# Gated linear recurrence, convolution and MLP blocks over 640 tokens

A Trainium2 kernel in Tile, and a series of changes to it. Each change is traced through the code, then its result is given.

Activations lie with channels on partitions and the 640 tokens (128 prompt, 512 sample) along the free dimension. `fetch` loads weight blocks, splits each into a high and a low `float32r` part, and `unit_k` sums three products into a PSUM tile. For each head, `linear` projects q, v and gates while `scan_slot` runs the previous head's stages, which build scores in `hs.s`, states in `hs.st` and the head output in `o_all`. `o_squares` and `out_head` normalise each head, and later phases run the MLP, convolution and norms with background steps taken from `bg`. Semaphores and slots follow from tile accesses: tag `mm` and tag `sc` have three PSUM slots each, and tag `ax` has two.

## The inputs

The reference program's inputs, by name, type and shape:

~~~text
x_prompt: float32 [1, 128, 1024]
x_sample: float32 [1, 512, 1024]
c: float32 [1, 1024]
state_hgrn: float32 [1, 1, 2, 8, 128, 128]
c_ctx: float32 [1024]
w_mod: float32 [2, 1024, 6144]
b_mod: float32 [2, 6144]
norm_mix: float32 [2, 1024]
norm_mlp: float32 [2, 1024]
hgrn_w_in: float32 [1, 1024, 5120]
hgrn_lb_fwd: float32 [1, 1024]
hgrn_lb_bwd: float32 [1, 1024]
hgrn_g_norm: float32 [1, 1024]
hgrn_w_out: float32 [1, 1024, 1024]
conv_w_pw1: float32 [1, 1024, 2048]
conv_w_dw: float32 [1, 31, 1024]
conv_b_dw: float32 [1, 1024]
conv_ln_g: float32 [1, 1024]
conv_ln_b: float32 [1, 1024]
conv_w_pw2: float32 [1, 1024, 1024]
mlp_w1: float32 [2, 1024, 4096]
mlp_w2: float32 [2, 4096, 1024]
final_norm: float32 [1024]
~~~

## The kernel

This version passes the check below.

~~~python
from contextlib import ExitStack
import numpy as np
import concourse.bass as bass
import concourse.tile as tile
from concourse import mybir
from concourse._compat import with_exitstack
F32 = mybir.dt.float32
F32R = mybir.dt.float32r
U8 = mybir.dt.uint8
AF = mybir.ActivationFunctionType
ALU = mybir.AluOpType
PSUM = bass.MemoryType.PSUM
P = 128
D = 1024
KT = D // P
NCTX = 128
NLAT = 512
NT = NCTX + NLAT
HALF = NT // 2
NTILE = NT // P
HEADS = 8
GRID_W = 64
CONV_K = 31
PAD = CONV_K // 2
EPS = 1e-6
K_MAX = float(np.float32(1.0 - 1e-6))
UW = 3 * PAD + NT
YW = NT + PAD
LEVELS = (1, 2, 4, 8, 16, 32, 64)
SB = 32
NMASK = LEVELS.index(SB)
VEC = {}
_n = 0
for _name, _w in (("c", 16), ("b_mod", 96), ("norm_mix", 16), ("norm_mlp", 16), ("g_norm", 8), ("lb", 16),
                  ("b_dw", 8), ("ln_g", 8), ("ln_b", 8), ("final_norm", 8), ("w_dw", 8 * CONV_K)):
    VEC[_name] = slice(_n, _n + _w)
    _n += _w
NVEC = _n
HW = 336
CUT = 304
CA = 5
TM0 = True
ND = (1, 3, 5, 7)
ND0 = (0, 2, 4, 6)
CB = 6
COLS = (((0, HALF), (HALF, NT)), ((0, CUT), (CUT, NT)))
def segs(lo, hi):
    r = []
    if lo < NCTX:
        r.append((0, lo, min(hi, NCTX)))
    if hi > NCTX:
        r.append((1, max(lo, NCTX), hi))
    return r
def ap(t, off, dims):
    b = t[:]
    return bass.AP(tensor=b.tensor, offset=b.offset + off, ap=[list(b.ap[0])] + [list(d) for d in dims])
@with_exitstack
def hybrid_step(ctx: ExitStack, tc: tile.TileContext, xt, vec, pos, masks, ident_in, state, c_rows, w_mod0, w_modt,
                w_in, w_out, w_pw1, w_pw2, w_mlp, y, new_state):
    nc = tc.nc
    act, dve, pe, pool, sync = nc.scalar, nc.vector, nc.tensor, nc.gpsimd, nc.sync
    const = ctx.enter_context(tc.tile_pool(name="const", bufs=1))
    raw = ctx.enter_context(tc.tile_pool(name="raw", bufs=4))
    wpool = ctx.enter_context(tc.tile_pool(name="wpool", bufs=5))
    hpool = ctx.enter_context(tc.tile_pool(name="hpool", bufs=KT))
    mmp = ctx.enter_context(tc.tile_pool(name="mmp", bufs=3, space=PSUM))
    scp = ctx.enter_context(tc.tile_pool(name="scp", bufs=3, space=PSUM))
    axp = ctx.enter_context(tc.tile_pool(name="axp", bufs=2, space=PSUM))
    vt = const.tile([P, NVEC], F32, name="vt")
    pe_t = const.tile([P, 4, 8 + GRID_W], F32, name="pe_t")
    sync.dma_start(pe_t[:], pos)
    ident = const.tile([P, P], F32, name="ident")
    mask = const.tile([P, NMASK, SB], U8, name="mask")
    ones = const.tile([P, P], F32, name="ones")
    pool.memset(ones[:], 1.0)
    eps = const.tile([P, 2], F32, name="eps")
    pool.memset(eps[:, 0:1], EPS)
    pool.memset(eps[:, 1:2], EPS * P)
    def v(name):
        return vt[:, VEC[name]]
    mod = const.tile([P, 2, 48, 2], F32, name="mod")
    amod = const.tile([P, 2, 2, KT, 2], F32, name="amod")
    def mod_done(layer, j, src):
        bm = ap(vt, VEC["b_mod"].start + layer * 48 + j * 16, [[4, 4], [1, 4], [0, 2]])
        dst = ap(mod, (layer * 48 + j * 16) * 2, [[8, 4], [2, 4], [1, 2]])
        dve.tensor_tensor(dst, src, bm, ALU.add)
        for which in range(2):
            if j != (0, 2)[which]:
                continue
            base = (layer * 48 + (8, 32)[which]) * 2
            nw = VEC[("norm_mix", "norm_mlp")[which]].start + layer * 8
            dve.scalar_tensor_tensor(
                amod[:, layer, which].rearrange("p k s -> p (k s)"), ap(mod, base, [[1, 16]]), 1.0,
                ap(vt, nw, [[1, 8], [0, 2]]), ALU.add, ALU.mult)
    def mod_steps(cbs, raw_m, scratch, layer, j0, wm):
        for s in range(2):
            cr = raw.tile([P, D], F32, tag="rw", name="cr")
            sync.dma_start(cr[:], c_rows[s:s + 1].partition_broadcast(P))
            act.activation(cbs[:, s], cr[:], AF.Sigmoid)
            dve.tensor_tensor(cbs[:, s], cbs[:, s], cr[:], ALU.mult)
        box = {}
        def step(i, s):
            if s == 0:
                box["w"] = wm()
                sync.dma_start(box["w"][:], w_modt[layer * 32 + i - 16 * (1 - layer)])
            tc.keep_in_program_order(dve.scalar_tensor_tensor(
                scratch, box["w"][:], 1.0, cbs[:, s], ALU.mult, ALU.mult, accum_out=raw_m[:, i, s:s + 1]))
            if s == 1 and i % 16 == 15:
                mod_done(layer, i // 16, ap(raw_m, (i - 15) * 2, [[8, 4], [2, 4], [1, 2]]))
        return [lambda i=i, q=q: step(i, q) for i in range(16 * j0, 48) for q in range(2)]
    def mvec(layer, chunk, m, s):
        return mod[:, layer, chunk * 8 + m, s:s + 1]
    MLP = [[[w_mlp[l, c, u] for u in range(16)] for c in range(4)] for l in range(2)]
    PW1 = [w_pw1[u] for u in range(16)]
    PW2 = [w_pw2[u] for u in range(8)]
    plan = [w_in[u] for u in range(40)] + [w_out[u] for u in range(8)] * 2
    plan += MLP[0][0]
    both_n = len(plan)
    plan += MLP[0][1] + MLP[0][2] + MLP[0][3]
    busy = len(plan)
    plan += MLP[0][1][:CA] + PW1 + MLP[0][1][CA:] + MLP[0][2] + MLP[0][3] + PW2 + PW1
    plan += MLP[1][0] + MLP[1][1] + MLP[1][2] + PW2
    calm = len(plan)
    plan += MLP[1][3][:CB] + MLP[1][0] + MLP[1][1] + MLP[1][2] + MLP[1][3][:CB] + MLP[1][3][CB:]
    split_w = []
    pos_w = [0]
    def fetch(upto):
        while len(split_w) < min(upto, len(plan)):
            i = len(split_w)
            rw = raw.tile([P, KT, P], F32, tag="rw", name="rw")
            sync.dma_start(rw[:], plan[i])
            wh = wpool.tile([P, KT, P], F32R, tag="wh", name="wh")
            wl = wpool.tile([P, KT, P], F32R, tag="wl", name="wl")
            act.copy(wh[:], rw[:])
            eng = pool if i in (0, 2) or 40 <= i < both_n or busy <= i < calm or (both_n <= i < busy and i % 2) else dve
            step = KT // 4 if eng is pool else KT
            for k in range(0, KT, step):
                eng.tensor_tensor(wl[:, k:k + step], rw[:, k:k + step], wh[:, k:k + step].bitcast(F32), ALU.subtract)
            split_w.append((wh, wl))
    def split(src, hi, lo, eng=dve):
        act.copy(hi, src)
        eng.tensor_tensor(lo, src, hi.bitcast(F32), ALU.subtract)
    def new_act(tag):
        w = {"a": HALF, "b": HW}[tag]
        return [(hpool.tile([P, w], F32R, tag=tag + "h", name=tag + "h"),
                 hpool.tile([P, w], F32R, tag=tag + "l", name=tag + "l")) for _ in range(KT)]
    def unit_k(ps, w, acts, k, n, pin=None):
        wh, wl = w
        hi, lo = acts[k]
        first = pe.matmul(ps[:, :n], wh[:, k, :], hi[:, :n], start=k == 0, stop=False)
        if pin:
            pin(first, 0)
        pe.matmul(ps[:, :n], wl[:, k, :], hi[:, :n], start=False, stop=False)
        pe.matmul(ps[:, :n], wh[:, k, :], lo[:, :n], start=False, stop=k == KT - 1)
    def half_unit(w, acts, n):
        ps = mmp.tile([P, 512], F32, tag="mm", name="ps_mm")
        for k in range(KT):
            unit_k(ps, w, acts, k, n)
        return ps[:, :n]
    bg = []
    budget = [0.0, 2.4]
    def between():
        budget[0] += budget[1]
        while bg and budget[0] > 0:
            c, f = bg.pop(0)
            budget[0] -= c
            f()
        if not bg:
            budget[0] = 0.0
    def drain(mark=None):
        while bg:
            if mark is not None and mark not in bg:
                break
            bg.pop(0)[1]()
    def linear(n, acts, evac, cols, group=8, after=between, u0=0, done=None):
        first = pos_w[0]
        pos_w[0] += n
        for g0 in range(0, n, group):
            us = range(g0, min(g0 + group, n))
            for half in cols:
                lo, hi = cols[half]
                for u in us:
                    fetch(first + u + 3)
                    evac(u0 + u, half, lo, hi, half_unit(split_w[first + u], acts[half], hi - lo))
                    after()
                if done and g0 + group >= n:
                    done(half)
    def inv_rms(tp, acc, n, by_token):
        ps = axp.tile([P, 512], F32, tag="ax", name="ps_n")
        if not by_token:
            pe.matmul(ps[:, :n], ones[:], acc, start=True, stop=True)
            rs = tp.tile([P, HW], F32, tag="rs", name="rs")
            act.activation(rs[:, :n], ps[:, :n], AF.Sqrt, bias=eps[:, 0:1], scale=1.0 / D)
            dve.reciprocal(rs[:, :n], rs[:, :n])
            return rs[:, :n]
        c = n // 4
        rc = tp.tile([P, 4], F32, tag="rc", name="rc", bufs=2)
        for i in range(4):
            pe.matmul(ps[:c, 508 + i:509 + i], acc[:, i * c:(i + 1) * c], ones[:, 0:1], start=True, stop=True)
        act.activation(rc[:c], ps[:c, 508:512], AF.Sqrt, bias=eps[:c, 0:1], scale=1.0 / D)
        dve.reciprocal(rc[:c], rc[:c])
        for i in range(4):
            pe.matmul(ps[:, i * c:(i + 1) * c], rc[:c, i:i + 1].broadcast_to([c, P]), ident[:c, :c],
                      start=True, stop=True)
        return ps[:, :n]
    def rms_stat(tp, xs, n, by_token=False):
        box = {}
        def sq(k):
            if k == 0:
                box["acc"] = tp.tile([P, HW], F32, tag="nacc", name="nacc", bufs=2)
                act.activation(box["acc"][:, :n], xs(0), AF.Square)
            else:
                t = tp.tile([P, HW], F32, tag="nsq", name="nsq", bufs=2)
                act.activation(t[:, :n], xs(k), AF.Square)
                dve.tensor_tensor(box["acc"][:, :n], box["acc"][:, :n], t[:, :n], ALU.add)
        def fin():
            box["rs"] = inv_rms(tp, box["acc"][:, :n], n, by_token)
        return box, [(0.45, lambda k=k: sq(k)) for k in range(KT)] + [(0.3 if by_token else 2.1, fin)]
    def modulate(t, layer, which, k, lo, hi, eng=act):
        for s, a, b in segs(lo, hi):
            r, sc, bi = t[:, a - lo:b - lo], amod[:, layer, which, k, s:s + 1], mvec(layer, 3 * which, k, s)
            if eng is act:
                act.activation(r, r, AF.Identity, bias=bi, scale=sc)
            else:
                eng.tensor_scalar(r, r, sc, bi, ALU.mult, ALU.add)
    def norm_steps(tp, x, layer, which, acts, lo, hi, by_token, on_dve):
        n = hi - lo
        box, steps = rms_stat(tp, lambda k: x[:, k, lo:hi], n, by_token)
        def apply(k):
            t = tp.tile([P, HW], F32, tag="nt", name="nt", bufs=2)
            dve.tensor_tensor(t[:, :n], x[:, k, lo:hi], box["rs"], ALU.mult)
            modulate(t, layer, which, k, lo, hi, dve if k in on_dve else act)
            split(t[:, :n], acts[k][0][:, :n], acts[k][1][:, :n])
        return steps + [(0.85, lambda k=k: apply(k)) for k in range(KT)]
    def residual(x, layer, chunk):
        def evac(u, half, lo, hi, ps):
            for s, a, b in segs(lo, hi):
                dve.scalar_tensor_tensor(x[:, u, a:b], ps[:, a - lo:b - lo], mvec(layer, chunk, u, s),
                                         x[:, u, a:b], ALU.mult, ALU.add)
        return evac
    def load_x(x, engs):
        for k in range(KT):
            sync.dma_start(x[:, k], xt[:, k])
            if k < 4:
                src = ap(pe_t, k * (8 + GRID_W), [[1, 8], [0, GRID_W]])
            else:
                src = ap(pe_t, (k - 4) * (8 + GRID_W) + 8, [[0, 8], [1, GRID_W]])
            xs = x[:, k, NCTX:].rearrange("p (r c) -> p r c", c=GRID_W)
            engs[k % len(engs)].tensor_tensor(xs, xs, src, ALU.add)
    both = {0: COLS[0][0], 1: COLS[0][1]}
    h = {0: new_act("a"), 1: new_act("b")}
    first_ps = [[(mmp, "mm"), (scp, "sc")][half][0].tile([P, 512], F32, tag=("mm", "sc")[half], name=f"ps_f{half}")
                for half in (0, 1) for _ in range(3)]
    with tc.tile_pool(name="start", bufs=1) as st:
        x0 = st.tile([P, KT, NT], F32, name="x0")
        cs = st.tile([P, KT, 32], F32, name="cs")
        pool.memset(cs[:], 0.0)
        csg = st.tile([P, 16], F32, name="csg")
        n0 = VEC["lb"].start
        sync.dma_start(vt[:, :n0], vec[:, :n0])
        act.activation(csg[:], v("c"), AF.Sigmoid)
        dve.tensor_tensor(cs[:, :, 0:2], v("c").rearrange("p (k s) -> p k s", s=2),
                          csg[:].rearrange("p (k s) -> p k s", s=2), ALU.mult)
        load_x(x0, (pool, dve))
        sync.dma_start(ident[:], ident_in)
        sel4 = st.tile([P, 2], F32, name="sel4")
        dve.tensor_tensor(sel4[:], ident[:, 0:2], ident[:, 32:34], ALU.add)
        dve.tensor_tensor(sel4[:], sel4[:], ident[:, 64:66], ALU.add)
        dve.tensor_tensor(sel4[:], sel4[:], ident[:, 96:98], ALU.add)
        rs = st.tile([P, NT], F32, name="rs0")
        act.activation(rs[:, 0:16], csg[:], AF.Sqrt)
        acc = [st.tile([P, NT], F32, name=f"acc{i}") for i in range(2)]
        for k in range(KT):
            if k % 4 == 0:
                act.activation(acc[k // 4][:], x0[:, k], AF.Square)
            else:
                t = st.tile([P, NT], F32, tag="sq0", name="sq0", bufs=4)
                act.activation(t[:], x0[:, k], AF.Square)
                dve.tensor_tensor(acc[k // 4][:], acc[k // 4][:], t[:], ALU.add)
        wmb = {}
        def first_load(m0, m1):
            wmb[m0] = st.tile([P, 2, 2, KT, P], F32, tag="wmb", name="wmb", bufs=3)
            for m in range(m0, m1):
                sync.dma_start(wmb[m0][:, m - m0], w_mod0[m])
        def first_mods(m0, m1):
            wm, n = wmb[m0], m1 - m0
            ps = axp.tile([P, 512], F32, tag="ax", name="ps_m0")
            w = n * 2 * P
            for k in range(KT):
                g = k % 4
                pin(pe.matmul(ps[32 * g:32 * g + 32, :w], cs[:, k, :], wm[:, :n, :, k, :], start=k < 4, stop=k >= 4), k)
            row = st.tile([P, 512], F32, tag="row0", name="row0", bufs=2)
            act.copy(row[:, :w], ps[:, :w])
            wmb[m0] = row
        def first_vecs(m0, m1):
            row, n = wmb[m0], m1 - m0
            pt = axp.tile([P, 8], F32, tag="ax", name="pt_m0")
            for i in range(2 * n):
                pin(pe.matmul(pt[:, 2 * i:2 * i + 2], row[:, i * P:(i + 1) * P], sel4[:], start=True, stop=True), i)
            dve.tensor_tensor(ap(mod, m0 * 2, [[2, n], [16, 2], [1, 2]]), ap(pt, 0, [[4, n], [2, 2], [1, 2]]),
                              ap(vt, VEC["b_mod"].start + m0, [[1, n], [8, 2], [0, 2]]), ALU.add)
            dve.scalar_tensor_tensor(ap(amod, m0 * 2, [[1, 2 * n]]), ap(mod, (8 + m0) * 2, [[1, 2 * n]]), 1.0,
                                     ap(vt, VEC["norm_mix"].start + m0, [[1, n], [0, 2]]), ALU.add, ALU.mult)
        rc = st.tile([P, NTILE], F32, name="rc")
        def first_sums(j):
            if j == 0:
                wmb["s"] = axp.tile([P, 512], F32, tag="ax", name="ps_s0")
            ps = wmb["s"][:, 8 * j:8 * j + NTILE]
            for i in range(NTILE):
                pin(pe.matmul(ps[:, i:i + 1], acc[j][:, i * P:(i + 1) * P], ones[:, 0:1], start=True, stop=True), i)
            if j == 0:
                act.copy(rc[:], ps)
            else:
                dve.tensor_tensor(rc[:], ps, rc[:], ALU.add)
                act.activation(rc[:], rc[:], AF.Sqrt, bias=eps[:, 0:1], scale=1.0 / D)
                dve.reciprocal(rc[:], rc[:])
        def first_rms(i0, i1):
            ps = axp.tile([P, 512], F32, tag="ax", name="ps_r0")
            for i in range(i0, i1):
                pin(pe.matmul(ps[:, (i - i0) * P:(i - i0 + 1) * P], rc[:, i:i + 1].broadcast_to([P, P]), ident[:],
                              start=True, stop=True), i - i0)
            dve.tensor_copy(rs[:, i0 * P:i1 * P], ps[:, :(i1 - i0) * P])
        def first_norm(k0, k1):
            for k in range(k0, k1):
                pin(dve.tensor_tensor(x0[:, k], x0[:, k], rs[:], ALU.mult), int(k > 4))
                modulate(x0[:, k], 0, 0, k, 0, NT, dve)
                for half, (lo, hi) in enumerate(COLS[0]):
                    split(x0[:, k, lo:hi], h[half][k][0][:, :HALF], h[half][k][1][:, :HALF], (dve, pool)[half])
        def first_units(k, halves=(0, 1)):
            for half in halves:
                for u in range(3):
                    unit_k(first_ps[3 * half + u], split_w[u], h[half], k, HALF, pin)
        def pin(ins, i):
            if i == 0:
                tc.keep_in_program_order(ins)
        BLOCKS = ((0, 1), (1, 2), (2, 4), (4, 6), (6, 8))
        ORDER = "L0 F3 L1 W38 S0 W1 M0 S1 W2 R0 P0 R1 W6 N0 L2 M1 W2 P1 N1 L3 U0a M2 U0b P2 N2 U1 L4 U2a M3 U2b P3 N3 U3 U4a M4 U4b P4 N4 U5 U6 U7"
        for a in ORDER.split():
            i = int(a[1:].strip("ab"))
            if a[0] == "F":
                fetch(i)
            elif a[0] == "W":
                for _ in range(i):
                    pin(pe.matmul(first_ps[0][:, :P], ones[:], ones[:], start=True, stop=True), 0)
            elif a[0] == "S":
                first_sums(i)
            elif a[0] == "R":
                first_rms((0, 3)[i], (3, 5)[i])
            elif a[0] == "U":
                first_units(i, {"a": (0,), "b": (1,)}.get(a[-1], (0, 1)))
            else:
                {"L": first_load, "M": first_mods, "N": first_norm, "P": first_vecs}[a[0]](*BLOCKS[i])
        pos_w[0] = 3
        sync.dma_start(vt[:, n0:], vec[:, n0:])
        lbt = const.tile([P, 16], F32, name="lbt")
        lbe = const.tile([P, 16], F32, name="lbe")
        lbr = const.tile([P, 16], F32, name="lbr")
        dve.tensor_tensor(lbt[:], v("lb"), v("lb"), ALU.subtract)
        act.activation(lbe[:], lbt[:], AF.Exp)
        dve.reciprocal(lbr[:], lbe[:])
        dve.tensor_tensor(lbe[:], lbe[:], lbr[:], ALU.mult)
        dve.tensor_tensor(lbt[:], lbe[:], lbe[:], ALU.subtract)
        dve.tensor_scalar(lbt[:], lbt[:], 0.0, None, ALU.max)
        dve.tensor_scalar(lbt[:], lbt[:], -1.0, 1.0, ALU.mult, ALU.add)
        mf = st.tile([P, NMASK, SB], F32, name="mf")
        sync.dma_start(mf[:], masks)
        pool.tensor_copy(mask[:], mf[:])
    oright = ExitStack()
    op = oright.enter_context(tc.tile_pool(name="oall", bufs=1, side="right"))
    o_all = op.tile([P, HEADS, NT], F32, name="o_all")
    gp = oright.enter_context(tc.tile_pool(name="gp", bufs=1, side="right"))
    sel = gp.tile([P, 64], F32, name="sel")
    pool.memset(sel[:], 0.0)
    pool.memset(sel[:, 32:33], 1.0)
    rso = gp.tile([P, NT], F32, name="rso")
    def g_evac(u, half, lo, hi, ps):
        g = gp.tile([P, HALF], F32, tag="gs", name="gs", bufs=2)
        o = o_all[:, u, lo:hi]
        act.activation(g[:], ps, AF.Sigmoid)
        dve.tensor_tensor(g[:], ps, g[:], ALU.mult)
        dve.scalar_tensor_tensor(o, g[:], v("g_norm")[:, u:u + 1], o, ALU.mult, ALU.mult)
    def o_squares(ssq, heads):
        for half in range(2):
            for i in heads:
                sq = gp.tile([P, HALF], F32, tag="osq", name="osq", bufs=2)
                act.activation(sq[:], o_all[:, i, half * HALF:(half + 1) * HALF], AF.Square)
                g = i % 4
                pe.matmul(ssq[half][32 * g:32 * g + 32, :HALF], sel[:, 32 - i // 4:64 - i // 4], sq[:],
                          start=i < 4, stop=i >= 4)
    with tc.tile_pool(name="wm0", bufs=1) as wmp, tc.tile_pool(name="hd", bufs=1) as hd:
        KF, QB, KB, QF = 0, NT, 2 * NT, 3 * NT
        TOFF = {}
        off = 0
        for lv in LEVELS[1:] + (128,):
            TOFF[lv] = off
            off += NT // lv
        TW = off
        PARTS = ((0, 3), (3, 2))
        class Head:
            pass
        def proj_evac(hs):
            def evac(u, half, lo, hi, ps):
                if u == 0:
                    if half == 0:
                        hs.q = hd.tile([P, NT], F32, tag="q", name="q", bufs=2)
                    sg = hd.tile([P, HALF], F32, tag="sg", name="sg", bufs=2)
                    act.activation(sg[:], ps, AF.Sigmoid)
                    dve.tensor_tensor(hs.q[:, lo:hi], ps, sg[:], ALU.mult)
                elif u == 1:
                    if half == 0:
                        hs.v = hd.tile([P, NT], F32, tag="v", name="v")
                        hs.a = hd.tile([P, 4, NT], F32, tag="a", name="a", bufs=2)
                    act.copy(hs.v[:, lo:hi], ps)
                else:
                    d = u - 2
                    act.activation(hs.a[:, 2 * d, lo:hi], ps, AF.Sigmoid, scale=-1.0)
                    if half == 1:
                        dve.tensor_scalar(hs.a[:, 2 * d], hs.a[:, 2 * d], lbt[:, 8 * d + hs.i:8 * d + hs.i + 1],
                                          K_MAX, ALU.mult, ALU.min)
            return evac
        def blocks(x, y, evac, w=SB, other=False):
            ps = scp.tile([P, 512], F32, tag="sc", name="ps_sc")
            for t in range(NTILE):
                for r in range(0, P, w):
                    s0 = t * P + r
                    t0 = t * P + (r ^ w if other else r)
                    pe.matmul(ps[r:r + w, t * w:(t + 1) * w], x[:, s0:s0 + w], y[:, t0:t0 + w], start=True, stop=True,
                              tile_position=(0, r))
            evac(ps[:, :NTILE * w].rearrange("p (t c) -> p t c", c=w))
        def decay(hs, li):
            lv = LEVELS[li]
            a = hs.a
            nb = NT // (2 * lv)
            xy = hd.tile([P, 2, NT], F32, tag="xy", name="xy", bufs=2)
            act.copy(ap(xy, 0, [[2 * lv, 2 * nb], [lv, 2], [1, lv]]),
                     ap(a, 0, [[2 * lv, 2 * nb], [2 * NT + lv, 2], [1, lv]]))
            hs.xy[li] = xy
            base, tt = (NT, hs.g) if lv == 1 else (TW, hs.tot)
            o = 0 if lv == 1 else TOFF[lv]
            fw = ap(a, KF, [[QF - KF + lv, 2], [2 * lv, nb], [1, lv]])
            dve.tensor_tensor(fw, fw, ap(tt, o + 1, [[-1, 2], [2, nb], [0, lv]]), ALU.mult)
            bw = ap(a, QB, [[KB - QB + lv, 2], [2 * lv, nb], [1, lv]])
            dve.tensor_tensor(bw, bw, ap(tt, o + base + 1, [[-1, 2], [2, nb], [0, lv]]), ALU.mult)
            dve.tensor_tensor(ap(hs.tot, TOFF[2 * lv], [[TW, 2], [1, nb]]), ap(tt, o, [[base, 2], [2, nb]]),
                              ap(tt, o + 1, [[base, 2], [2, nb]]), ALU.mult)
        def stage_start(hs):
            a = hs.a
            hs.xy = {}
            hs.g = hd.tile([P, 2, NT], F32, tag="g", name="g")
            hs.tot = hd.tile([P, 2, TW], F32, tag="tot", name="tot")
            for d, (kk, qq) in enumerate(((KF, QF), (KB, QB))):
                act.activation(hs.g[:, d], a[:, kk // NT], AF.Copy, bias=1.0, scale=-1.0)
                dve.tensor_tensor(a[:, qq // NT], hs.q[:], hs.g[:, d], ALU.mult)
            ks = hd.tile([P, NT], F32, tag="ks", name="ks")
            hs.ks = ks
            dve.tensor_tensor(ks[:], a[:, KF // NT], a[:, KB // NT], ALU.add)
            hs.vt = hd.tile([P, NTILE, P], F32, tag="vt", name="vt_h")
            for t0, n in PARTS:
                ps = scp.tile([P, 512], F32, tag="sc", name="ps_vt")
                for j in range(n):
                    pe.transpose(ps[:, j * P:(j + 1) * P], hs.v[:, (t0 + j) * P:(t0 + j + 1) * P], ident[:])
                act.copy(hs.vt[:, t0:t0 + n], ps[:, :n * P].rearrange("p (t c) -> p t c", c=P))
            decay(hs, 0)
        def score(hs, li):
            if li < 0:
                hs.sc = hd.tile([P, NTILE, SB], F32, tag="scs", name="scs")
                blocks(hs.ks[:], hs.q[:], lambda ps: act.copy(hs.sc[:], ps))
                return
            x, y = hs.xy[li][:, 0], hs.xy[li][:, 1]
            if li < NMASK:
                blocks(x, y, lambda ps: dve.copy_predicated(hs.sc[:], ap(mask, li * SB, [[0, NTILE], [1, SB]]), ps))
                return
            def place(src, w, other):
                for r in range(0, P, w):
                    c = r ^ w if other else r
                    act.copy(hs.s[r:r + w, :, c:c + w], src[r:r + w])
            w = LEVELS[li]
            if w == SB:
                hs.s = hd.tile([P, NTILE, P], F32, tag="s", name="s")
                place(hs.sc, SB, False)
            blocks(x, y, lambda ps: place(ps, w, True), w, True)
        def stage_level(hs, li):
            score(hs, li - 2)
            decay(hs, li)
        FW_T = (0, 1, 2, 3)
        BW_T = (0, 4, 3, 2)
        def stage_kt(hs):
            hs.kt = hd.tile([P, 8, P], F32, tag="g", name="kt")
            for d, tiles in enumerate((FW_T, BW_T)):
                ps = scp.tile([P, 512], F32, tag="sc", name="ps_kt")
                for i, t in enumerate(tiles):
                    pe.transpose(ps[:, i * P:(i + 1) * P], hs.a[:, 2 * d, t * P:(t + 1) * P], ident[:])
                act.copy(hs.kt[:, 4 * d:4 * d + 4], ps[:].rearrange("p (t c) -> p t c", c=P))
        def stage_state(hs):
            score(hs, len(LEVELS) - 1)
            hs.st = hd.tile([P, 2, 3, P], F32, tag="st", name="st")
            for d, tiles in enumerate((FW_T, BW_T)):
                ps = scp.tile([P, 512], F32, tag="sc", name="ps_u")
                for i, t in enumerate(tiles):
                    pe.matmul(ps[:, i * P:(i + 1) * P], hs.kt[:, 4 * d + i], hs.vt[:, t], start=True, stop=True)
                ns = hd.tile([P, P], F32, tag="ns", name="ns", bufs=2)
                act.copy(ns[:], ps[:, :P])
                sync.dma_start(new_state[d, hs.i], ns[:])
                for i in range(1, 4):
                    dve.scalar_tensor_tensor(hs.st[:, d, i - 1], hs.si[:, d] if i == 1 else hs.st[:, d, i - 2],
                                             ap(hs.tot, d * TW + TOFF[128] + tiles[i], [[1, 1]]),
                                             ps[:, i * P:(i + 1) * P], ALU.mult, ALU.add)
        def stage_out(hs):
            for t0, n in PARTS:
                ps = scp.tile([P, 512], F32, tag="sc", name="ps_o")
                for j in range(n):
                    t = t0 + j
                    o = ps[:, j * P:(j + 1) * P]
                    pe.matmul(o, hs.vt[:, t], hs.s[:, t], start=True, stop=t == 0)
                    if t:
                        sf = hs.si[:, 0] if t == 1 else hs.st[:, 0, t - 2]
                        sb = hs.si[:, 1] if t == 4 else hs.st[:, 1, 3 - t]
                        pe.matmul(o, sf, hs.a[:, 3, t * P:(t + 1) * P], start=False, stop=False)
                        pe.matmul(o, sb, hs.a[:, 1, t * P:(t + 1) * P], start=False, stop=True)
                act.copy(o_all[:, hs.i, t0 * P:(t0 + n) * P], ps[:, :n * P])
        def stages(hs):
            return [lambda: stage_start(hs)] + [lambda i=i: stage_level(hs, i) for i in range(1, len(LEVELS))] + \
                [lambda: score(hs, len(LEVELS) - 2), lambda: stage_kt(hs), lambda: stage_state(hs), lambda: stage_out(hs)]
        todo, mods = [], []
        slot = [0, 0]
        NSTAGE = len(LEVELS) + 3.5
        def scan_slot():
            slot[0] += 1
            while todo and slot[1] * 8 < slot[0] * NSTAGE:
                todo.pop(0)()
                slot[1] += 1
            slot[3] += slot[2]
            while mods and slot[3] >= 1:
                mods.pop(0)()
                slot[3] -= 1
        slot += [0, 0]
        MODS, MODG = 1.0, 1.0
        for i in range(HEADS):
            hs = Head()
            hs.i = i
            if i == 1:
                mods += mod_steps(wmp.tile([P, 2, D], F32, name="cbs"), wmp.tile([P, 48, 2], F32, name="raw_m"),
                                  wmp.tile([P, D], F32, name="scr")[:], 0, 1,
                                  lambda: raw.tile([P, D], F32, tag="rw", name="wm"))
            slot[:] = [0, 0, MODS if i else 0, 0]
            hs.si = hd.tile([P, 2, P], F32, tag="si", name="si", bufs=2)
            sync.dma_start(hs.si[:], state[:, :, i])
            if i == 0:
                for u in range(3):
                    for half in range(2):
                        proj_evac(hs)(u, half, *both[half], first_ps[3 * half + u][:, :HALF])
                linear(1, h, proj_evac(hs), both, 1, scan_slot, u0=3)
            else:
                linear(4, h, proj_evac(hs), both, 2, scan_slot)
            while todo:
                todo.pop(0)()
            todo = stages(hs)
        slot[:] = [0, 0, MODG, 0]
        ssq = [axp.tile([P, 512], F32, tag="ax", name=f"ssq{i}") for i in range(2)]
        o_squares(ssq, range(4))
        linear(4, h, g_evac, both, 1, scan_slot)
        while todo or mods:
            (todo or mods).pop(0)()
    xpool = ctx.enter_context(tc.tile_pool(name="xpool", bufs=1))
    xr = xpool.tile([P, KT, NT], F32, name="xr")
    tp = ctx.enter_context(tc.tile_pool(name="tp", bufs=1))
    hidp = ctx.enter_context(tc.tile_pool(name="hidp", bufs=KT))
    def new_hid(half):
        t = "cd"[half]
        return [(hidp.tile([P, HW], F32R, tag=t + "h", name=t + "h"),
                 hidp.tile([P, HW], F32R, tag=t + "l", name=t + "l")) for _ in range(KT)]
    load_x(xr, (pool,))
    o_squares(ssq, range(4, 8))
    for half in range(2):
        lo, hi = both[half]
        act.activation(rso[:, lo:hi], ssq[half][:, :HALF], AF.Sqrt, bias=eps[:, 1:2], scale=1.0 / P)
        dve.reciprocal(rso[:, lo:hi], rso[:, lo:hi])
    on = {0: new_hid(0), 1: new_hid(1)}
    def out_head(i, half):
        lo, hi = both[half]
        ps = axp.tile([P, 512], F32, tag="ax", name="ps_rb")
        r = 32 * (i % 4) + i // 4
        pe.matmul(ps[:, :HALF], ident[:, r:r + 1].broadcast_to([P, P]), rso[:, lo:hi], start=True, stop=True)
        o = o_all[:, i, lo:hi]
        dve.tensor_tensor(o, ps[:, :HALF], o, ALU.mult)
        split(o, on[half][i][0][:, :HALF], on[half][i][1][:, :HALF])
    def g_last(u, half, lo, hi, ps):
        g_evac(u, half, lo, hi, ps)
        if u == 4:
            for i in range(4):
                out_head(i, half)
        out_head(u, half)
    linear(4, h, g_last, both, 4, lambda: None, 4)
    oright.close()
    rp = ctx.enter_context(tc.tile_pool(name="rp", bufs=2))
    def hid_evac(hid):
        def evac(u, half, lo, hi, ps):
            n = hi - lo
            r = rp.tile([P, HW], F32, tag="hr", name="hr")
            act.activation(r[:, :n], ps, AF.Relu)
            dve.tensor_tensor(r[:, :n], ps, r[:, :n], ALU.mult)
            split(r[:, :n], hid[half][u][0][:, :n], hid[half][u][1][:, :n])
        return evac
    hid = {}
    def mlp_in(layer, cols, group=8, u0=0, n=KT):
        for half in cols:
            if u0 == 0:
                hid[half] = new_hid(half)
        linear(n, h, hid_evac(hid), cols, group, u0=u0)
    def mlp_out(layer, cols, group=8, done=None):
        linear(8, hid, residual(xr, layer, 5), cols, group, done=done)
    def start_norm(layer, which, half, cols, first=True, by_token=False, on_dve=ND):
        h[half] = new_act("ab"[half])
        steps = norm_steps(tp, xr, layer, which, h[half], *cols, by_token, on_dve)
        bg[:] = steps + bg if first else bg + steps
        return steps[-1]
    A0, B0 = ({0: COLS[0][0]}, {1: COLS[0][1]})
    A1, B1 = ({0: COLS[1][0]}, {1: COLS[1][1]})
    both1 = {0: COLS[1][0], 1: COLS[1][1]}
    budget[1] = 3.0
    for cols in (A0, B0):
        linear(8, on, residual(xr, 0, 2), cols, done=lambda half: start_norm(0, 1, half, COLS[0][half], False, TM0, ND0))
    drain()
    with tc.tile_pool(name="wm1", bufs=1) as wmp:
        scratch = wmp.tile([P, D], F32, name="scratch")
        bg.extend((1.2, f) for f in mod_steps(
            wmp.tile([P, 2, D], F32, name="cbs"), wmp.tile([P, 48, 2], F32, name="raw_m"), scratch[:], 1, 0,
            lambda: wmp.tile([P, D], F32, tag="wm", name="wm", bufs=3)))
        budget[1] = 1.8
        mlp_in(0, both, 4)
        mlp_out(0, both, 4)
        budget[1] = 1.2
        for c in (1, 2, 3):
            mlp_in(0, A0)
            mlp_out(0, A0)
        drain()
    cv = ctx.enter_context(tc.tile_pool(name="cv", bufs=1))
    halo = cv.tile([P, KT, 2 * PAD + 1], F32, name="halo")
    ub, gsg = {}, {}
    UA = 3 * PAD + HALF - PAD
    def glu(half):
        def evac(u, _, lo, hi, ps):
            i = u // 2
            if u % 2 == 0:
                gsg[i] = cv.tile([P, HALF], F32, tag="gsg", name="gsg", bufs=2)
                act.activation(gsg[i][:], ps, AF.Sigmoid)
                return
            t = cv.tile([P, 2 * PAD + 1 + HALF + PAD], F32, tag="ub", name="ub", bufs=KT)
            ub[i] = t
            if half == 0:
                pool.memset(t[:, 0:PAD], 0.0)
                pool.memset(t[:, PAD + NCTX:2 * PAD + NCTX], 0.0)
                dve.tensor_tensor(t[:, PAD:PAD + NCTX], ps[:, :NCTX], gsg[i][:, :NCTX], ALU.mult)
                dve.tensor_tensor(t[:, 2 * PAD + NCTX:2 * PAD + HALF], ps[:, NCTX:], gsg[i][:, NCTX:], ALU.mult)
                act.copy(halo[:, i], t[:, HALF - 1:HALF + 2 * PAD])
            else:
                act.copy(t[:, 0:2 * PAD + 1], halo[:, i])
                pool.memset(t[:, 2 * PAD + 1 + HALF:], 0.0)
                dve.tensor_tensor(t[:, 2 * PAD + 1:2 * PAD + 1 + HALF], ps, gsg[i][:], ALU.mult)
            if i % 2:
                bg.extend(conv_steps(half, i - 1))
            if i == KT - 1:
                bg.extend(ln_steps(half))
        return evac
    lnb = {}
    def conv_steps(half, i0):
        n = COLS[1][half][1] - COLS[1][half][0]
        m = n + PAD if half == 0 else n
        box = {}
        def tap(i, j):
            wd = VEC["w_dw"].start + i * CONV_K + j
            w = vt[:, wd:wd + 1]
            u = ub[i]
            if j == 0:
                box[i] = scp.tile([P, 512], F32, tag="sc", name="ps_cv")
                dve.tensor_scalar(box[i][:, :m], u[:, 0:m], w, v("b_dw")[:, i:i + 1], ALU.mult, ALU.add)
            elif j < CONV_K - 1:
                dve.scalar_tensor_tensor(box[i][:, :m], u[:, j:j + m], w, box[i][:, :m], ALU.mult, ALU.add)
            else:
                if i == 0:
                    lnb["y"] = cv.tile([P, KT, HW], F32, tag="yc", name="yc")
                y = lnb["y"]
                for a, b, d in (((0, NCTX, 0), (NCTX + PAD, m, NCTX)) if half == 0 else ((0, m, 0),)):
                    dve.scalar_tensor_tensor(y[:, i, d:d + b - a], u[:, j + a:j + b], w, box[i][:, a:b],
                                             ALU.mult, ALU.add)
                if i == 1:
                    lnb["sum"] = tp.tile([P, HW], F32, tag="nacc", name="lsum", bufs=2)
                    dve.tensor_tensor(lnb["sum"][:, :n], y[:, 0, :n], y[:, 1, :n], ALU.add)
                elif i > 1:
                    dve.tensor_tensor(lnb["sum"][:, :n], lnb["sum"][:, :n], y[:, i, :n], ALU.add)
        return [(0.47, lambda i=i, j=j: tap(i, j)) for j in range(CONV_K) for i in (i0, i0 + 1)]
    def ln_steps(half):
        n = COLS[1][half][1] - COLS[1][half][0]
        h[half] = new_act("ab"[half])
        acts = h[half]
        def mean():
            ps = axp.tile([P, 512], F32, tag="ax", name="ps_mu")
            pe.matmul(ps[:, :n], ones[:], lnb["sum"][:, :n], start=True, stop=True)
            lnb["mu"] = cv.tile([P, HW], F32, tag="mu", name="mu")
            act.activation(lnb["mu"][:, :n], ps[:, :n], AF.Copy, scale=1.0 / D)
        def sub(k):
            dve.tensor_tensor(lnb["y"][:, k, :n], lnb["y"][:, k, :n], lnb["mu"][:, :n], ALU.subtract)
        box, steps = rms_stat(tp, lambda k: lnb["y"][:, k, :n], n)
        def fin(k):
            y = lnb["y"][:, k, :n]
            dve.tensor_tensor(y, y, box["rs"], ALU.mult)
            act.activation(y, y, AF.Silu, bias=v("ln_b")[:, k:k + 1], scale=v("ln_g")[:, k:k + 1])
            split(y, acts[k][0][:, :n], acts[k][1][:, :n])
        return ([(0.5, mean)] + [(0.4, lambda k=k: sub(k)) for k in range(KT)] + steps
                + [(0.8, lambda k=k: fin(k)) for k in range(KT)])
    def pw1(half):
        linear(16, h, glu(half), (A0, B0)[half])
    def pw2(half):
        linear(8, h, residual(xr, 1, 2), (A1, B1)[half])
    budget[1] = 2.4
    m = start_norm(1, 0, 0, COLS[0][0])
    mlp_in(0, B0, n=CA)
    drain(m)
    pw1(0)
    mlp_in(0, B0, u0=CA, n=KT - CA)
    mlp_out(0, B0)
    for c in (2, 3):
        mlp_in(0, B0)
        mlp_out(0, B0)
    drain()
    m = start_norm(1, 0, 1, COLS[0][1])
    pw2(0)
    drain(m)
    m = start_norm(1, 1, 0, COLS[1][0])
    pw1(1)
    drain(m)
    for c in (0, 1, 2):
        mlp_in(1, A1)
        mlp_out(1, A1)
    drain()
    pw2(1)
    m = start_norm(1, 1, 1, COLS[1][1])
    mlp_in(1, A1, n=CB)
    drain(m)
    for c in (0, 1, 2):
        mlp_in(1, B1)
        mlp_out(1, B1)
    mlp_in(1, B1, n=CB)
    mlp_in(1, both1, 2, u0=CB, n=KT - CB)
    def final_norm(half):
        lo, hi = COLS[1][half]
        n = hi - lo
        box, steps = rms_stat(tp, lambda k: xr[:, k, lo:hi], n, half == 1)
        def out(k):
            dve.scalar_tensor_tensor(xr[:, k, lo:hi], xr[:, k, lo:hi], v("final_norm")[:, k:k + 1], box["rs"],
                                     ALU.mult, ALU.mult)
            sync.dma_start(y[:, k, lo:hi], xr[:, k, lo:hi])
        bg.extend(steps + [(0.5, lambda k=k: out(k)) for k in range(KT)])
    mlp_out(1, both1, 4, final_norm)
    drain()
def _cols(a):
    return a.reshape(-1, P).T
def _pack_w(w, m0=None):
    k, m = w.shape
    return np.ascontiguousarray(w.reshape(k // P, P, m // P, P).transpose(2, 1, 0, 3))
def _consts():
    f = np.float32
    nf = D // 4
    omega = (f(1.0) / (f(10000.0) ** (np.arange(nf, dtype=f) / f(nf)))).astype(f)
    er = np.arange(NLAT // GRID_W, dtype=f)[:, None] * omega
    ec = np.arange(GRID_W, dtype=f)[:, None] * omega
    tr = np.concatenate([np.sin(er), np.cos(er)], -1).astype(f)
    tcol = np.concatenate([np.sin(ec), np.cos(ec)], -1).astype(f)
    pos = np.concatenate([tr.reshape(-1, 4, P).transpose(2, 1, 0), tcol.reshape(-1, 4, P).transpose(2, 1, 0)], 2)
    i = np.arange(P)
    r, t = i[:, None] % SB, i[None, :SB]
    masks = np.stack([(r // b // 2 == t // b // 2) & (r // b != t // b) for b in LEVELS[:NMASK]], 1).astype(f)
    return {"pos": pos, "masks": masks, "ident": np.eye(P, dtype=f)}
def _layout(x):
    x = {k: np.asarray(a) for k, a in x.items()}
    d = {}
    tok = np.concatenate([x["x_prompt"][0], x["x_sample"][0]], 0)
    d["xt"] = tok.T.reshape(KT, P, NT).transpose(1, 0, 2)
    cc = np.stack([x["c_ctx"], x["c"][0]], 0).reshape(2, KT, P).transpose(2, 1, 0).reshape(P, 16)
    wd = x["conv_w_dw"][0].reshape(CONV_K, KT, P).transpose(2, 1, 0).reshape(P, KT * CONV_K)
    d["vec"] = np.concatenate(
        [cc] + [_cols(x[n]) for n in ("b_mod", "norm_mix", "norm_mlp", "hgrn_g_norm")]
        + [_cols(np.concatenate([x["hgrn_lb_fwd"], x["hgrn_lb_bwd"]], 0))]
        + [_cols(x[n]) for n in ("conv_b_dw", "conv_ln_g", "conv_ln_b", "final_norm")] + [wd], 1)
    d.update(_consts())
    d["state"] = x["state_hgrn"][0, 0].transpose(2, 0, 1, 3)
    d["c_rows"] = np.stack([x["c_ctx"], x["c"][0]], 0)
    d["w_mod0"] = x["w_mod"][0][:, :2 * D].reshape(KT, P, 2, KT, P).transpose(3, 1, 2, 0, 4)
    d["w_modt"] = np.concatenate([x["w_mod"][0].T.reshape(48, P, D)[16:], x["w_mod"][1].T.reshape(48, P, D)], 0)
    wi = _pack_w(x["hgrn_w_in"][0])
    order = [s * 8 + h for h in range(HEADS) for s in range(4)] + [32 + h for h in range(HEADS)]
    d["w_in"] = wi[order]
    d["w_out"] = _pack_w(x["hgrn_w_out"][0])
    p1 = _pack_w(x["conv_w_pw1"][0])
    d["w_pw1"] = p1[[s * 8 + i for i in range(KT) for s in (1, 0)]]
    d["w_pw2"] = _pack_w(x["conv_w_pw2"][0])
    ml = []
    for l in range(2):
        w1 = _pack_w(x["mlp_w1"][l]).reshape(4, 8, P, KT, P)
        w2 = x["mlp_w2"][l].reshape(4, D, D)
        w2 = np.stack([_pack_w(w2[c]) for c in range(4)], 0)
        ml.append(np.concatenate([w1, w2], 1))
    d["w_mlp"] = np.stack(ml, 0)
    return {k: np.ascontiguousarray(a) for k, a in d.items()}
_INS = ["xt", "vec", "pos", "masks", "ident", "state", "c_rows", "w_mod0", "w_modt", "w_in", "w_out", "w_pw1", "w_pw2", "w_mlp"]
def kernel(**inputs):
    import concourse.bacc as _bacc
    import concourse.tile as _tile
    from concourse.bass_utils import run_bass_kernel_spmd as _run
    host = _layout(inputs)
    nc = _bacc.Bacc("TRN2", target_bir_lowering=False, num_devices=1)
    args, arrays = [], {}
    for name in _INS:
        a = host[name]
        arrays[f"in_{name}"] = a
        args.append(nc.dram_tensor(f"in_{name}", a.shape, mybir.dt.from_np(a.dtype), kind="ExternalInput").ap())
    args.append(nc.dram_tensor("out_y", (P, KT, NT), F32, kind="ExternalOutput").ap())
    args.append(nc.dram_tensor("out_s", (2, HEADS, P, P), F32, kind="ExternalOutput").ap())
    with _tile.TileContext(nc) as tc:
        hybrid_step(tc, *args)
    r = _run(nc, [arrays], core_ids=[0]).results[0]
    yt = np.asarray(r["out_y"]).transpose(2, 1, 0).reshape(NT, D)
    st = np.asarray(r["out_s"]).reshape(1, 1, 2, HEADS, P, P)
    return yt[None, :NCTX], yt[None, NCTX:], st
~~~

## The check

Each version is built for the chip and then run in the instruction-level simulator with its race detector on. The run must end, and the outputs must be finite and agree with the reference within bounds. A version can fail by a data race (a PSUM bank conflict among them), a semaphore race, a deadlock, NaN or inf, wrong values, a read of memory that it has not written, or a refusal by the build. The simulator fills memory that was never written with NaN and refuses most reads of bytes that still belong to an earlier tile. Tile gives a tile its slot at its first write; tiles of one tag take their slots in the order in which the code first writes them, while other ready work may be reordered; a deadlock over slots is found when the kernel is built.

## Change 1, to the kernel above

~~~diff
--- before.py
+++ after.py
@@ -511,7 +511,7 @@
                 for j in range(n):
                     t = t0 + j
                     o = ps[:, j * P:(j + 1) * P]
-                    pe.matmul(o, hs.vt[:, t], hs.s[:, t], start=True, stop=t == 0)
+                    pe.matmul(o, hs.s[:, t], hs.vt[:, t], start=True, stop=t == 0)
                     if t:
                         sf = hs.si[:, 0] if t == 1 else hs.st[:, 0, t - 2]
                         sb = hs.si[:, 1] if t == 4 else hs.st[:, 1, 3 - t]
~~~

In `stage_out`, the first matmul of each tile now takes `hs.s[:, t]` as its stationary operand and `hs.vt[:, t]` as its moving operand. Two things are to be checked: whether the three products accumulated into `o` share one orientation of tokens and value channels, and whether `o_all` receives channels on partitions, as `o_squares` and `g_evac` read it.

`blocks` takes keys as the stationary operand and queries as the moving one, so `hs.s` has key tokens on rows and query tokens in columns. `hs.vt` is `pe.transpose` of `hs.v`: key tokens on rows, value channels in columns. A matmul computes `lhsT.T @ rhs` (the Trainium skill, "TensorE: Matmul & The Clock Gate"), so `pe.matmul(o, hs.s[:, t], hs.vt[:, t], start=True, stop=t == 0)` gives token rows and channel columns. `pe.matmul(o, sf, hs.a[:, 3, t * P:(t + 1) * P], start=False, stop=False)` gives channel rows and token columns, and so does the `sb` line. All are 128 by 128, so for t = 1 to 4 the adds mix transposed matrices element by element.

For t = 0 the first product stands alone, and `act.copy` moves it into `o_all` unturned, with tokens on partitions. `o_squares` sums over partitions, so it adds tokens instead of channels, and `g_evac` scales row p by channel p's `g_norm`. The prompt tokens (tile 0) and the sample tokens (tiles 1 to 4) both come out wrong.

Verdict: it gives wrong values.

Result: the version gave wrong values.

~~~text
output 0 (1, 128, 1024): relative error 1.158e+00 (under 2e-2 is asked for); farthest at (0, 66, 278): -36.57514572143555 for 33.075801849365234
output 1 (1, 512, 1024): relative error 1.142e+00 (under 2e-2 is asked for); farthest at (0, 65, 87): 54.73648452758789 for -23.00932502746582
output 2 (1, 1, 2, 8, 128, 128): relative error 2.254e-06 (under 2e-2 is asked for); farthest at (0, 0, 1, 3, 42, 7): 8.389039039611816 for 8.389114379882812
~~~

## Change 2, to the kernel above

~~~diff
--- before.py
+++ after.py
@@ -369,24 +369,12 @@
     op = oright.enter_context(tc.tile_pool(name="oall", bufs=1, side="right"))
     o_all = op.tile([P, HEADS, NT], F32, name="o_all")
     gp = oright.enter_context(tc.tile_pool(name="gp", bufs=1, side="right"))
-    sel = gp.tile([P, 64], F32, name="sel")
-    pool.memset(sel[:], 0.0)
-    pool.memset(sel[:, 32:33], 1.0)
-    rso = gp.tile([P, NT], F32, name="rso")
     def g_evac(u, half, lo, hi, ps):
         g = gp.tile([P, HALF], F32, tag="gs", name="gs", bufs=2)
         o = o_all[:, u, lo:hi]
         act.activation(g[:], ps, AF.Sigmoid)
         dve.tensor_tensor(g[:], ps, g[:], ALU.mult)
         dve.scalar_tensor_tensor(o, g[:], v("g_norm")[:, u:u + 1], o, ALU.mult, ALU.mult)
-    def o_squares(ssq, heads):
-        for half in range(2):
-            for i in heads:
-                sq = gp.tile([P, HALF], F32, tag="osq", name="osq", bufs=2)
-                act.activation(sq[:], o_all[:, i, half * HALF:(half + 1) * HALF], AF.Square)
-                g = i % 4
-                pe.matmul(ssq[half][32 * g:32 * g + 32, :HALF], sel[:, 32 - i // 4:64 - i // 4], sq[:],
-                          start=i < 4, stop=i >= 4)
     with tc.tile_pool(name="wm0", bufs=1) as wmp, tc.tile_pool(name="hd", bufs=1) as hd:
         KF, QB, KB, QF = 0, NT, 2 * NT, 3 * NT
         TOFF = {}
@@ -506,24 +494,43 @@
                                              ap(hs.tot, d * TW + TOFF[128] + tiles[i], [[1, 1]]),
                                              ps[:, i * P:(i + 1) * P], ALU.mult, ALU.add)
         def stage_out(hs):
+            hs.ss = hd.tile([P, NTILE], F32, tag="ss", name="ss", bufs=2)
+            hs.ps_o = []
             for t0, n in PARTS:
                 ps = scp.tile([P, 512], F32, tag="sc", name="ps_o")
                 for j in range(n):
                     t = t0 + j
                     o = ps[:, j * P:(j + 1) * P]
-                    pe.matmul(o, hs.vt[:, t], hs.s[:, t], start=True, stop=t == 0)
+                    pe.matmul(o, hs.s[:, t], hs.vt[:, t], start=True, stop=t == 0)
                     if t:
                         sf = hs.si[:, 0] if t == 1 else hs.st[:, 0, t - 2]
                         sb = hs.si[:, 1] if t == 4 else hs.st[:, 1, 3 - t]
-                        pe.matmul(o, sf, hs.a[:, 3, t * P:(t + 1) * P], start=False, stop=False)
-                        pe.matmul(o, sb, hs.a[:, 1, t * P:(t + 1) * P], start=False, stop=True)
+                        pe.matmul(o, hs.a[:, 3, t * P:(t + 1) * P], sf, start=False, stop=False)
+                        pe.matmul(o, hs.a[:, 1, t * P:(t + 1) * P], sb, start=False, stop=True)
+                    junk = hd.tile([P, P], F32, tag="ns", name="osq", bufs=2)
+                    act.activation(junk[:], o, AF.Square, accum_out=hs.ss[:, t:t + 1])
+                hs.ps_o.append(ps)
+            act.activation(hs.ss[:], hs.ss[:], AF.Sqrt, bias=eps[:, 1:2], scale=1.0 / P)
+            dve.reciprocal(hs.ss[:], hs.ss[:])
+            hs.ot = hd.tile([P, NT], F32, tag="ks", name="ot")
+            for (t0, n), ps in zip(PARTS, hs.ps_o):
+                for j in range(n):
+                    t = t0 + j
+                    act.activation(hs.ot[:, t * P:(t + 1) * P], ps[:, j * P:(j + 1) * P], AF.Copy,
+                                   scale=hs.ss[:, t:t + 1])
+        def stage_turn(hs):
+            for t0, n in PARTS:
+                ps = axp.tile([P, 512], F32, tag="ax", name="ps_ot")
+                for j in range(n):
+                    pe.transpose(ps[:, j * P:(j + 1) * P], hs.ot[:, (t0 + j) * P:(t0 + j + 1) * P], ident[:])
                 act.copy(o_all[:, hs.i, t0 * P:(t0 + n) * P], ps[:, :n * P])
         def stages(hs):
             return [lambda: stage_start(hs)] + [lambda i=i: stage_level(hs, i) for i in range(1, len(LEVELS))] + \
-                [lambda: score(hs, len(LEVELS) - 2), lambda: stage_kt(hs), lambda: stage_state(hs), lambda: stage_out(hs)]
+                [lambda: score(hs, len(LEVELS) - 2), lambda: stage_kt(hs), lambda: stage_state(hs), lambda: stage_out(hs),
+                 lambda: stage_turn(hs)]
         todo, mods = [], []
         slot = [0, 0]
-        NSTAGE = len(LEVELS) + 3.5
+        NSTAGE = len(LEVELS) + 4.5
         def scan_slot():
             slot[0] += 1
             while todo and slot[1] * 8 < slot[0] * NSTAGE:
@@ -556,8 +563,6 @@
                 todo.pop(0)()
             todo = stages(hs)
         slot[:] = [0, 0, MODG, 0]
-        ssq = [axp.tile([P, 512], F32, tag="ax", name=f"ssq{i}") for i in range(2)]
-        o_squares(ssq, range(4))
         linear(4, h, g_evac, both, 1, scan_slot)
         while todo or mods:
             (todo or mods).pop(0)()
@@ -570,20 +575,10 @@
         return [(hidp.tile([P, HW], F32R, tag=t + "h", name=t + "h"),
                  hidp.tile([P, HW], F32R, tag=t + "l", name=t + "l")) for _ in range(KT)]
     load_x(xr, (pool,))
-    o_squares(ssq, range(4, 8))
-    for half in range(2):
-        lo, hi = both[half]
-        act.activation(rso[:, lo:hi], ssq[half][:, :HALF], AF.Sqrt, bias=eps[:, 1:2], scale=1.0 / P)
-        dve.reciprocal(rso[:, lo:hi], rso[:, lo:hi])
     on = {0: new_hid(0), 1: new_hid(1)}
     def out_head(i, half):
         lo, hi = both[half]
-        ps = axp.tile([P, 512], F32, tag="ax", name="ps_rb")
-        r = 32 * (i % 4) + i // 4
-        pe.matmul(ps[:, :HALF], ident[:, r:r + 1].broadcast_to([P, P]), rso[:, lo:hi], start=True, stop=True)
-        o = o_all[:, i, lo:hi]
-        dve.tensor_tensor(o, ps[:, :HALF], o, ALU.mult)
-        split(o, on[half][i][0][:, :HALF], on[half][i][1][:, :HALF])
+        split(o_all[:, i, lo:hi], on[half][i][0][:, :HALF], on[half][i][1][:, :HALF])
     def g_last(u, half, lo, hi, ps):
         g_evac(u, half, lo, hi, ps)
         if u == 4:
~~~

Each head's output is now formed with tokens on partitions, normalised in `stage_out` from `hs.ss`, and transposed into `o_all` by a new `stage_turn`, replacing `o_squares` and `rso`. Two things are to be checked: whether `hs.ot`, in the `ks` slot, and both held `ps_o` tiles get slots without a cyclic wait, and whether all products summed in `o` are token by channel.

Tag `ks` has one slot. `hs.ks` is written in `stage_start` and read when `stage_level(hs, 1)` calls `score(hs, li - 2)`. `hs.ot` is written later, in `stage_out`, and read by the transposes of `stage_turn`. `while todo:` empties the list before `todo = stages(hs)`, so the next head's `ks` follows those reads. Tag `sc` has three slots. The Sqrt over `hs.ss` needs five columns, so both `ps_o` are held, taking two. Earlier `ps_u` tiles are freed by readers in `stage_state`, which need nothing from `stage_out`. `ps_ot` uses the two `ax` slots. Every wait points backwards.

`hs.s` transposed times `hs.vt` is token by channel. `hs.a[:, 3, ...]` and `hs.a[:, 1, ...]` are key dimension by token, so stationary they give token by channel with `sf` and `sb`. A later `start=True` in the bank clears written bits, not data (the Trainium skill, "PSUM — Partial Sum Buffer"), and each tile's group, of one matmul for t = 0 and three for the others, ends before the next one starts. `accum_out` sums 128 channels per token, and `stage_turn` restores channels to partitions.

Verdict: it passes the check.

Result: the version passed the check.

## Change 3, on top of change 2

~~~diff
--- before.py
+++ after.py
@@ -501,7 +501,7 @@
                 for j in range(n):
                     t = t0 + j
                     o = ps[:, j * P:(j + 1) * P]
-                    pe.matmul(o, hs.s[:, t], hs.vt[:, t], start=True, stop=t == 0)
+                    pe.matmul(o, hs.vt[:, t], hs.s[:, t], start=True, stop=t == 0)
                     if t:
                         sf = hs.si[:, 0] if t == 1 else hs.st[:, 0, t - 2]
                         sb = hs.si[:, 1] if t == 4 else hs.st[:, 1, 3 - t]
~~~

The first matmul of each tile in `stage_out` now has `hs.vt[:, t]` stationary and `hs.s[:, t]` moving, while the two state matmuls keep their operand order. Two things are to be checked: whether each column of `hs.ss` holds one sum of squares per token, and whether the first product has the same row and column meaning as the state products added to `o`.

`act.activation(junk[:], o, AF.Square, accum_out=hs.ss[:, t:t + 1])` adds squares along the columns of `o`, giving one sum per row. For t = 0 the first product is all of `o`. With `hs.vt[:, t]` stationary, its columns, the value channels, become the rows, and the query tokens of `hs.s[:, t]` become the columns. `hs.ss[:, 0]` therefore holds 128 sums over tokens, one per channel. The `AF.Copy` then scales each channel by them, and `stage_turn` transposes the tile, so `o_all` gets tokens on partitions where `g_evac` applies `g_norm` by channel.

For t = 1 to 4, `pe.matmul(o, hs.a[:, 3, t * P:(t + 1) * P], sf, start=False, stop=False)` and the `sb` line give token rows and channel columns. The first product has channel rows and token columns. All three are 128 by 128, so they accumulate without complaint, and element (p, c) adds channel p of token c to channel c of token p. Prompt and sample outputs are both wrong.

Verdict: it gives wrong values.

Result: the version gave wrong values.

~~~text
output 0 (1, 128, 1024): relative error 1.158e+00 (under 2e-2 is asked for); farthest at (0, 66, 278): -36.57514190673828 for 33.075801849365234
output 1 (1, 512, 1024): relative error 1.142e+00 (under 2e-2 is asked for); farthest at (0, 65, 87): 54.736473083496094 for -23.00932502746582
output 2 (1, 1, 2, 8, 128, 128): relative error 2.254e-06 (under 2e-2 is asked for); farthest at (0, 0, 1, 3, 42, 7): 8.389039039611816 for 8.389114379882812
~~~
